# A change to a kernel

A Trainium2 kernel in raw Bass. Each change is traced through the code before it is run; then its result is given, and at the end why.

## The inputs

From the reference program:

~~~python
D_MODEL = 1024
BATCH = 1
SEQ = 2048
DEPTH = 1
CHUNK = 64
HEAD_DIM = 64
ROPE_THETA = 10000.0
NORM_EPS = 1e-6
NEG_INF = -1e30
A_Q_HEADS = 8
A_KV_HEADS = 2
A_GROUP = A_Q_HEADS // A_KV_HEADS
WINDOW = 128
A_BAND = WINDOW // CHUNK
B_HEADS = 8
B_PREV_CHUNKS = 8
B_BAND = B_PREV_CHUNKS + 1
REL_CLIP = 256
N_REL = 2 * REL_CLIP + 1
A_Q_W = A_Q_HEADS * HEAD_DIM
A_KV_W = A_KV_HEADS * HEAD_DIM
B_W = B_HEADS * HEAD_DIM
MIX_W = A_Q_W + B_W
D_IN = A_Q_W + 2 * A_KV_W + 3 * B_W
MEM_LEN = 256
X_HEADS = 4
X_HEAD_DIM = D_MODEL // X_HEADS
D_FF = -(-8 * D_MODEL // (3 * 256)) * 256
kernel_name = 'hymba_style_chunk_streaming_block'
_drawn_inputs = setup_inputs
def setup_inputs(seed: int = 0) -> dict:
    key = jax.random.key(seed)
    ks = jax.random.split(key, 24)
    f32 = jnp.float32
    def nrm(k, shape, scale):
        return jax.random.normal(k, shape, f32) * scale
    def gain(k, n):
        return 1.0 + 0.05 * jax.random.normal(k, (DEPTH, n), f32)
    x = jax.random.normal(ks[0], (BATCH, SEQ, D_MODEL), f32)
    mem = jax.random.normal(ks[1], (BATCH, MEM_LEN, D_MODEL), f32)
    offset = jax.random.randint(ks[2], (BATCH, 1), 0, 4096, dtype=jnp.int32)
    positions = (offset + jnp.arange(SEQ, dtype=jnp.int32)[None, :]).astype(jnp.int32)
    return {
        'x': x,
        'mem': mem,
        'positions': positions,
        'g_mix': gain(ks[3], D_MODEL),
        'w_in': nrm(ks[4], (DEPTH, D_MODEL, D_IN), D_MODEL ** -0.5),
        'b_in': nrm(ks[5], (DEPTH, D_IN), 0.02),
        'sinks': nrm(ks[6], (DEPTH, A_Q_HEADS), 0.5),
        'rel_bias': nrm(ks[7], (DEPTH, B_HEADS, N_REL), 0.1),
        'g_grp_a': gain(ks[8], A_Q_W),
        'g_grp_b': gain(ks[9], B_W),
        'w_out': nrm(ks[10], (DEPTH, MIX_W, D_MODEL), MIX_W ** -0.5),
        'g_cross': gain(ks[11], D_MODEL),
        'g_mem': gain(ks[12], D_MODEL),
        'w_cq': nrm(ks[13], (DEPTH, D_MODEL, D_MODEL), D_MODEL ** -0.5),
        'w_ckv': nrm(ks[14], (DEPTH, D_MODEL, 2 * D_MODEL), D_MODEL ** -0.5),
        'w_co': nrm(ks[15], (DEPTH, D_MODEL, D_MODEL), D_MODEL ** -0.5),
        'g_ffn': gain(ks[16], D_MODEL),
        'w_gate': nrm(ks[17], (DEPTH, D_MODEL, D_FF), D_MODEL ** -0.5),
        'w_up': nrm(ks[18], (DEPTH, D_MODEL, D_FF), D_MODEL ** -0.5),
        'w_down': nrm(ks[19], (DEPTH, D_FF, D_MODEL), D_FF ** -0.5),
        'g_final': 1.0 + 0.05 * jax.random.normal(ks[20], (D_MODEL,), f32),
    }
def setup_inputs(seed=0):
    import zlib
    import numpy as np
    out = dict(_drawn_inputs(seed))
    spreads = {}
    factors = {'sinks': 8.0, 'g_cross': 8.0, 'g_mem': 8.0, 'g_ffn': 8.0}
    for name, (base, spread) in spreads.items():
        noise = np.random.default_rng([zlib.crc32(name.encode()), seed]).standard_normal(out[name].shape)
        drawn = base * np.exp(spread * noise) if base else spread * noise
        out[name] = __import__('jax').numpy.asarray(drawn.astype(out[name].dtype))
    for name, factor in factors.items():
        out[name] = (out[name] * factor).astype(out[name].dtype)
    return out
~~~

## The kernel

This version passes the check below. Parts that the changes do not touch are left out, as marked.

~~~python
import math
from contextlib import ExitStack, nullcontext
import numpy as np
import concourse.bass as bass
from concourse import mybir
F32 = mybir.dt.float32
F32R = mybir.dt.float32r
I32 = mybir.dt.int32
ALU = mybir.AluOpType
ACT = mybir.ActivationFunctionType
AX = mybir.AxisListType
P = 128
D = 1024
SEQ = 2048
HALF = SEQ // 2
KT = D // P
NT = SEQ // P
HT = HALF // P
BANK = 512
HD = 64
# ... lines 21 to 25 left out
N_PAIR = 4
A_WIN, B_WIN = 2, 5
REL_CLIP = 256
N_REL = 2 * REL_CLIP + 1
MEM = 256
# ... lines 31 to 36 stand in the diff
V_HEADS = 10
N_QK = 13
EXT = 768
def split3(pe, out, l_hi, l_lo, r_hi, r_lo, first, last):
# ... lines 41 to 43 left out
def raw(ap):
    return ap.bitcast(F32)
class Room:
    def __init__(self, nc, ctx, stage, side="left"):
        self.nc, self.ctx, self.stage, self.sems, self.side = nc, ctx, stage, [], side
        ctx.callback(self.close)
        self.s_gate = self.sem("s_gate")
    def gate(self, engine):
        engine.sem_inc(self.s_gate, 1)
    def sb(self, name, shape, dt=F32):
        return self.ctx.enter_context(self.nc.sbuf_tensor(f"{self.stage}_{name}", shape, dt, side=self.side))
    def bank(self, name, n=1):
        return self.ctx.enter_context(self.nc.psum_tensor(f"{self.stage}_{name}", [P, n * BANK], F32))
    def sem(self, name):
        semaphore = self.nc.alloc_semaphore(f"{self.stage}_{name}")
        self.sems.append(semaphore)
        return semaphore
    def close(self):
        self.nc.clear_and_free_semaphores(self.sems)
        self.nc.all_engine_barrier()
RING = 2
def made(n):
    return n + 1 + RING
# ... lines 67 to 76 stand in the diff
        self.ms = room.sb("ms", [P, 2, groups])
        self.rs = room.sb("rs", [P, 2, groups])
# ... lines 79 to 85 stand in the diff
        self.s_xn = room.sem("s_xn")
        self.s_turned = room.sem("s_turned")
        self.s_hi = room.sem("s_turned_hi")
        self.s_lo = room.sem("s_turned_lo")
        self.s_power = room.sem("s_power")
# ... lines 91 to 102 left out
    def act_square(self, act, n, j, use):
        x = self.x[:, j, :]
        if use is not None:
            act.wait_ge(self.s_x[j], 16 * use + 16)
# ... lines 107 to 113 left out
    def pool_rsqrt(self, pool, n, j):
# ... lines 115 to 117 left out
        pool.tensor_scalar(self.ms[:, j, :], self.ss[:, j, :], float(self.groups) / D, EPS,
                           ALU.mult, ALU.add).then_inc(self.s_ms, 1)
# ... lines 120 to 122 left out
    def dve_scale(self, dve, n, j):
# ... lines 124 to 127 left out
        for g in range(self.groups):
            cols = slice(g * w, (g + 1) * w)
# ... lines 130 to 158 left out
class Rows:
    def __init__(self, room):
        self.x = room.sb("x", [P, 2, D])
        self.xn = room.sb("xn", [P, 2, D])
        self.junk = room.sb("junk", [P, D])
        self.ss, self.ms, self.rs = (room.sb(n, [P, 2]) for n in ("ss", "ms", "rs"))
        self.power = room.sb("power", [P, 1])
        self.turned = [room.bank(f"turned{b}") for b in range(2)]
        self.s_x = [room.sem(f"s_rows_in{j}") for j in range(2)]
        self.s_power = room.sem("s_power")
        self.s_ss = room.sem("s_ss")
        self.s_ms = room.sem("s_ms")
        self.s_rs = room.sem("s_rs")
        self.s_xn = room.sem("s_xn")
        self.s_turned = room.sem("s_turned")
        self.s_hi = room.sem("s_turned_hi")
        self.s_lo = room.sem("s_turned_lo")
    def load(self, sp, n, rows):
        if n >= 2:
            sp.wait_ge(self.s_xn, n - 1)
        sp.dma_start(self.x[:, n % 2, :], rows).then_inc(self.s_x[n % 2], 16)
# ... lines 180 to 182 left out
    def square(self, act, n):
        act.wait_ge(self.s_x[n % 2], 16 * (n // 2) + 16)
# ... lines 185 to 190 left out
    def rsqrt(self, pool, n):
# ... lines 192 to 195 left out
        pool.tensor_scalar(self.ms[:, j], self.ss[:, j], 1.0 / D, EPS, ALU.mult, ALU.add).then_inc(self.s_ms, 1)
        pool.wait_ge(self.s_ms, n + 1)
        pool.tensor_tensor(self.rs[:, j], self.ms[:, j], self.power[:, :], ALU.pow).then_inc(self.s_rs, 1)
    def scale(self, dve, n, gain):
# ... lines 200 to 202 left out
        dve.scalar_tensor_tensor(self.xn[:, n % 2, :], self.x[:, n % 2, :], self.rs[:, n % 2:n % 2 + 1], gain,
                                 ALU.mult, ALU.mult).then_inc(self.s_xn, 1)
# ... lines 205 to 219 left out
    def low(self, dve, n, lo, hi):
        for b in range(2):
            dve.wait_ge(self.s_hi, 2 * n + b + 1)
            dve.tensor_tensor(lo[:, 4 * b:4 * b + 4, :], self.turned[b][:, :].rearrange("p (k t) -> p k t", k=4),
                              raw(hi[:, 4 * b:4 * b + 4, :]), ALU.subtract).then_inc(self.s_lo, 1)
N_BLK = SEQ // BANK
BT = BANK // P
# ... lines 227 to 229 left out
class InWeights:
    def __init__(self, kept, source):
        self.source = source
        self.raw = kept.sb("wq_raw", [P, Q_SLOTS, D])
        self.hi = kept.sb("wq_hi", [P, Q_SLOTS, D], F32R)
        self.lo = kept.sb("wq_lo", [P, Q_SLOTS, D], F32R)
        self.s_in = [kept.sem(f"s_wq_in{j}") for j in range(Q_SLOTS)]
        self.s_hi = kept.sem("s_wq_hi")
        self.s_lo = kept.sem("s_wq_lo")
        self.s_acc = kept.sem("s_wq_acc")
    def load(self, sp, i):
        if i >= Q_SLOTS:
            sp.wait_ge(self.s_lo, i - Q_SLOTS + 1)
        sp.dma_start(self.raw[:, i % Q_SLOTS, :], self.source[i % Q_ITEMS]).then_inc(self.s_in[i % Q_SLOTS], 16)
    def high(self, act, i):
        act.wait_ge(self.s_in[i % Q_SLOTS], 16 * (i // Q_SLOTS) + 16)
        if i >= Q_SLOTS:
            act.wait_ge(self.s_acc, i - Q_SLOTS + 1)
        act.activation(self.hi[:, i % Q_SLOTS, :], self.raw[:, i % Q_SLOTS, :], ACT.Copy).then_inc(self.s_hi, 1)
# ... lines 249 to 252 left out
def stage_products(nc, mem, g_mem, g_cross_t, w_k, w_v, w_cq_t, w_co, m_d, n_d, x, g_mix, ident, gain_x, s_gain_x,
                   h0, weights):
    with ExitStack() as ctx:
        room = Room(nc, ctx, "prod")
        rows = Rows(room)
# ... lines 258 to 266 left out
        OUTS = 4
# ... lines 268 to 273 left out
        s_const = room.sem("s_const")
# ... lines 275 to 282 left out
        s_st = [room.sem(f"s_stored{i}") for i in range(OUTS)]
# ... lines 284 to 292 left out
        def used(n):
            part, d = divmod(n, KT)
# ... lines 295 to 318 left out
        with nc.Block() as block:
            @block.sync
            def _(sp):
                def load(n):
                    if n >= SLOTS:
                        sp.wait_ge(s_wlo, n - SLOTS + 1)
                    sp.dma_start(w_raw[:, n % SLOTS, :], source(n)).then_inc(s_w[n % SLOTS], 16)
                def store(g):
                    sp.wait_ge(s_even, out_count(group_end(g), 0))
                    sp.wait_ge(s_odd, out_count(group_end(g), 1))
                    if g < 2 * XH:
                        h, b = divmod(g, 2)
                        at = m_d.rearrange("p (k c) -> p k c", k=KT)[:, 4 * b:4 * b + 4, h * MEM:(h + 1) * MEM]
                        sp.dma_start(at, out[:, g % OUTS, :].rearrange("p (k c) -> p k c", k=4)
                                     ).then_inc(s_st[g % OUTS], 16)
                    else:
                        t = g - 2 * XH
                        sp.dma_start(n_d[:, t * D:(t + 1) * D], out[:, g % OUTS, :]).then_inc(s_st[g % OUTS], 16)
# ... lines 337 to 451 left out
            def _(pe):
# ... lines 453 to 456 left out
                for a in range(TOTAL):
# ... lines 458 to 484 left out
                    else:
# ... lines 486 to 490 left out
                        cols, mem_at = slice(c * BANK, (c + 1) * BANK), slice(mt * P, (mt + 1) * P)
# ... lines 492 to 499 left out
def stage_qkv(nc, x, ident, gain, h0, weights, b_in_t, positions, freq, rel_rev, ext_d, bias_d, qk_d, v_d):
    with ExitStack() as ctx:
        room = Room(nc, ctx, "qkv")
        rows = Rows(room)
        h1 = [room.sb(f"h1{part}", [P, KT, BANK], F32R) for part in range(2)]
        hs = (h0, h1)
        OB = 4
# ... lines 507 to 528 left out
        s_const = room.sem("s_const")
        s_ohi = room.sem("s_out_hi")
        s_olo = room.sem("s_out_lo")
        s_st = [room.sem(f"s_stored{j}") for j in range(OB)]
# ... lines 533 to 573 left out
        with nc.Block() as block:
            @block.sync
            def _(sp):
                def store(o):
                    sp.wait_ge(s_olo, o + 1)
                    b, j = divmod(o, N_OUT)
                    for part, buf in enumerate((o_hi, o_lo)):
                        sp.dma_start(qk_d[part, j, :, b * BANK:(b + 1) * BANK], raw(buf[:, o % OB, :])
                                     ).then_inc(s_st[o % OB], 16)
# ... lines 583 to 669 left out
            def _(act):
# ... lines 671 to 683 left out
                for i in range(TOTAL + 1):
# ... lines 685 to 693 left out
                    if phase == 3:
                        h, at = block_tile(t)
# ... lines 696 to 710 left out
                    else:
# ... lines 712 to 715 left out
                        for head in (0, HD):
                            for to, of in ((0, HD // 2), (HD // 2, 0)):
                                act.dma_start(swapped[head + to:head + to + HD // 2, r % 2, :],
                                              y[head + of:head + of + HD // 2, r % 3, :]).then_inc(s_swap[r % 2], 16)
# ... lines 720 to 724 left out
            def _(dve):
                dve.wait_ge(s_const, 32)
# ... lines 727 to 757 left out
                def rotate(r):
                    dve.wait_ge(s_swap[r % 2], 64 * (r // 2) + 64)
                    dve.tensor_tensor(swapped[:, r % 2, :], swapped[:, r % 2, :], sin[:, r // Q_ROT % 2, :],
                                      ALU.mult).then_inc(s_part, 1)
# ... lines 762 to 769 left out
                for i in range(TOTAL + 2):
# ... lines 771 to 780 left out
                    if kind(i) == "unrot":
                        o = unrot_out(i)
                        dve.wait_ge(s_ohi, o + 1)
                        dve.scalar_tensor_tensor(o_lo[:, o % OB, :], acc[i % ACCS][:, :], bias[:, m:m + 1],
                                                 raw(o_hi[:, o % OB, :]), ALU.add, ALU.subtract).then_inc(s_olo, 1)
                    elif kind(i) == "rot":
# ... lines 787 to 795 left out
                        dve.tensor_tensor(cos_part[:, r % 2, :], y[:, r % 3, :], cos[:, b % 2, :],
                                          ALU.mult).then_inc(s_part, 1)
# ... lines 798 to 812 left out
                    if phase == 3:
                        h, at = block_tile(t)
# ... lines 815 to 828 left out
            def _(pe):
# ... lines 830 to 836 left out
                for i in range(TOTAL):
                    b, m = divmod(i, Q_ITEMS)
                    if m == 0 and b >= 1:
                        pe.wait_ge(rows.s_lo, 2 * BT * b)
# ... lines 841 to 850 left out
                    if phase == 2:
                        rows.turn(pe, ident[:, :], t)
                    if i >= 1 and kind(i - 1) == "v":
# ... lines 854 to 857 left out
                        for q in range(BT):
                            last = pe.transpose(v_turned[v % 2][:, q * P:(q + 1) * P],
                                                vy[:, v % 2, q * P:(q + 1) * P], ident[:, :])
                        last.then_inc(s_vt, 1)
class OutWeights:
    def __init__(self, kept, source):
# ... lines 864 to 869 stand in the diff
    NB = len(UNITS_ALL)
    def is_a(u):
        return JOBS[UNITS_ALL[u][0]][0] == "a"
    def win(u):
        return A_WIN if is_a(u) else B_WIN
    def heads(u):
        return 2 if is_a(u) else 1
    def tiles(u):
        return min(UNITS_ALL[u][1] + 1, win(u))
    def width(u):
        return tiles(u) * P - (CHUNK if is_a(u) and tiles(u) == win(u) else 0)
# ... lines 881 to 896 left out
        kind, x = JOBS[J]
# ... lines 898 to 901 left out
        kind, x = JOBS[J]
        return (x % 4,) if kind == "b" else (x % 2 * 2, x % 2 * 2 + 1)
    def k_slot(J):
        kind, x = JOBS[J]
        return x % 2 if kind == "b" else x // 2
    def loads(J):
        kind, x = JOBS[J]
        return 2 if kind == "a" and x % 2 == 1 else 7
    loaded = [16 * sum(loads(j) for j in range(J % 2, J + 1, 2) if j > 0) for J in range(len(JOBS))]
    def after(engine, semaphore, value):
        if value > 0:
            engine.wait_ge(semaphore, value)
    with ExitStack() as ctx:
        room = Room(nc, ctx, "att")
        ident = room.sb("ident", [P, P])
        q_t = room.sb("q", [P, 4, SEQ], F32R)
        k_t = [room.sb(f"k{part}", [P, 2, SEQ], F32R) for part in range(2)]
# ... lines 919 to 921 left out
        sink = room.sb("sink", [P, 8])
# ... lines 923 to 935 left out
        s_const = room.sem("s_const")
        s_first = [room.sem(f"s_first{z}") for z in range(4)]
# ... lines 938 to 943 left out
        s_sink = room.sem("s_sink")
        s_t = [room.sem(f"s_turned{p}") for p in range(2)]
        s_copied = [room.sem(f"s_copied{p}") for p in range(2)]
        s_o = room.sem("s_o")
        s_den = room.sem("s_den")
        s_out = room.sem("s_out")
        s_st = [room.sem(f"s_st{j}") for j in range(2)]
        s_zero = room.sem("s_zero")
# ... lines 952 to 957 stand in the diff
            if not blocks(u, piece):
                return
            after(engine, s_o, u - 1)
            engine.wait_ge(s_t[piece], pieces_before(u + 1, piece))
# ... lines 962 to 965 left out
        with nc.Block() as block:
            @block.sync
            def _(sp):
                def load_q(J, part, cols, s_in):
                    kind, x = JOBS[J]
                    rows = slice(part * HD, (part + 1) * HD)
                    slots = q_slots(J)
                    if kind == "b":
                        sp.dma_start(raw(q_t[rows, slots[0], cols]),
                                     qk_d[part, x // 2, x % 2 * HD:(x % 2 + 1) * HD, cols]).then_inc(s_in, 16)
                    else:
# ... lines 977 to 998 stand in the diff
                        sp.wait_ge(s_max, NT * (J - 1))
                    sp.dma_start(bias[:, J % 2, :], bias_d[JOBS[J][1]]).then_inc(s_bias[J % 2], 16)
                def load_w(k):
                    if k >= 2:
# ... lines 1003 to 1009 stand in the diff
                load(1, slice(0, SEQ), slice(0, NT), s_ld[1])
                load_bias(1)
                load_w(0)
                load_w(1)
                for J in range(2, len(JOBS)):
                    sp.wait_ge(s_o, NT * (J - 1))
                    load(J, slice(0, SEQ), slice(0, NT), s_ld[J % 2])
# ... lines 1017 to 1022 stand in the diff
                pool.memset(probs_a[:, :, :], 0.0).then_inc(s_zero, 1)
                pool.memset(mask[:, :], 0.0).then_inc(s_zero, 1)
                pool.wait_ge(s_zero, 2)
# ... lines 1026 to 1028 left out
                for k in range(KT):
                    pool.wait_ge(s_win[k % 2], 16 * (k // 2) + 16)
                    pool.tensor_scalar(weight.hi[:, k, :], w_raw[:, k % 2, :], 1.0, 1.0, ALU.mult, ALU.mult
                                       ).then_inc(s_whi, 1)
                    pool.wait_ge(s_whi, k + 1)
                    pool.tensor_tensor(weight.lo[:, k, :], w_raw[:, k % 2, :], raw(weight.hi[:, k, :]), ALU.subtract
# ... lines 1035 to 1037 left out
            def _(act):
                def exps(u):
# ... lines 1040 to 1045 left out
                    for x in range(heads(u)):
                        at = slice((x + 1) * full - w, (x + 1) * full)
                        last = act.activation(probs(u, at), scores[:, u % 2, at], ACT.Exp,
                                              bias=minus[:, u % 4, x:x + 1], scale=0.125,
                                              accum_out=total[:, u % 4, x:x + 1])
                    if is_a(u):
                        last = act.activation(sink_exp[:, u % 4, :], below[:, u % 4, :], ACT.Exp, scale=0.125)
                    last.then_inc(s_exp, 1)
                def copied(out, in_):
                    return act.activation(out, in_, ACT.Copy)
                def store(pair):
                    act.wait_ge(s_out, pair_end(pair))
# ... lines 1058 to 1063 stand in the diff
                        copy(act, copied, step - 2, 0)
                    if step < NB:
# ... lines 1066 to 1086 stand in the diff
                        to = scores[:, u % 2, (x + 1) * full - w:(x + 1) * full]
                        if is_a(u):
                            head = JOBS[J][1] * 2 + x
                            add, start = mask[:, full - w:full], sink[:, head:head + 1]
# ... lines 1091 to 1111 left out
                def divide(u):
# ... lines 1113 to 1122 left out
                    if i == 0 and pair >= 2:
                        dve.wait_ge(s_st[pair % 2], 16 * (pair // 2))
                    dve.wait_ge(s_den, dens[u + 1])
                    first = 0 if is_a(u) else JOBS[J][1] % 2 * HD
                    at = out[:, pair % 2, i, first:first + n * HD].rearrange("p (h c) -> p h c", h=n)
                    dve.tensor_tensor(at, sum_o[u % 2][:, 0:n * HD].rearrange("p (h c) -> p h c", h=n),
                                      share[:, u % 4, 0:n].unsqueeze(2).to_broadcast([P, n, HD]),
                                      ALU.mult).then_inc(s_out, 1)
# ... lines 1131 to 1138 left out
            def _(pe):
                pe.wait_ge(s_ident, 2)
                def score(u):
                    J, i = UNITS_ALL[u]
                    if J == 0 and i % BT == 0:
                        pe.wait_ge(s_first[i // BT], 7 * 16)
# ... lines 1145 to 1158 left out
                def turn(u):
                    pe.wait_ge(s_exp, u + 1)
                    for piece in range(2):
# ... lines 1162 to 1164 left out
                        for z, (x, y) in enumerate(blocks(u, piece)):
                            at = (x + 1) * win(u) - tiles(u) + y
# ... lines 1167 to 1169 left out
                def values(u):
# ... lines 1171 to 1176 left out
                    for x in range(heads(u)):
                        for y in range(w):
                            first = (x * win(u) + y) * P
                            last = pe.matmul(sum_o[u % 2][:, x * HD:(x + 1) * HD],
                                             turned_sb[:, u % 2, first:first + P],
                                             v_t[:, k_slot(J), i + 1 - w + y, :], start=y == 0, stop=y == w - 1)
                    last.then_inc(s_o, 1)
                for step in range(NB + 3):
                    if step < NB:
                        score(step)
                    if 2 <= step < NB + 2:
                        turn(step - 2)
                    if step >= 3:
                        values(step - 3)
def over_pairs(engine, pairs, body):
    with engine.Fori(0, pairs - 1) as i:
        body(i, True)
# ... lines 1194 to 1203 stand in the diff
        res = room.sb("res", [P, 2, D])
        out = room.sb("out", [P, 2, D])
        acc = [room.bank(f"acc{i}") for i in range(4)]
        s_ident = room.sem("s_ident")
# ... lines 1208 to 1210 left out
        s_st = [room.sem(f"s_st{j}") for j in range(2)]
        s_m = room.sem("s_m")
        s_mhi = room.sem("s_m_hi")
        PAIRS = NT // 2
        assert PAIRS == KT
        with nc.Block() as block:
            @block.sync
# ... lines 1218 to 1226 stand in the diff
                            sp.wait_ge(norm.s_xn, made(n))
                            sp.dma_start(norm.x[:, j, :], rows_of(mix_d, n + 2)).then_inc(norm.s_x[j], 16)
                        sp.wait_ge(s_sum, n * 2 + 2 + 4)
                        sp.dma_start(rows_of(x2_d, n), out[:, j, :]).then_inc(s_st[j], 16)
                        if more:
                            sp.dma_start(res[:, j, :], rows_of(x, n + 2)).then_inc(s_res[j], 16)
                over_pairs(sp, PAIRS, pair)
                for j in range(2):
                    sp.wait_ge(s_st[j], 16 * PAIRS + 16)
            @block.gpsimd
            def _(pool):
                make_identity(room, pool, ident, s_ident)
                norm.start_pool(pool)
                with pool.Fori(0, PAIRS) as i:
# ... lines 1241 to 1244 left out
                    pool.tensor_tensor(m_sb[1][:, bass.ds(i, 1), :].rearrange("p a c -> p (a c)"), m_raw,
                                       raw(m_sb[0][:, bass.ds(i, 1), :]).rearrange("p a c -> p (a c)"),
                                       ALU.subtract).then_inc(s_mlo, 1)
                pool.wait_ge(s_mlo, PAIRS)
            @block.scalar
            def _(act):
# ... lines 1251 to 1257 left out
                for part in range(2):
                    k = slice(part * KT // 2, (part + 1) * KT // 2)
                    act.dma_start(raw(m_sb[1][:, k, :].rearrange("p k c -> p (k c)")),
                                  m_d[:, k.start * D:k.stop * D]).then_inc(s_m, 16)
# ... lines 1262 to 1271 left out
            def _(dve):
                norm.start_dve(dve)
                dve.sem_inc(s_sum, 4)
                for j in range(2):
                    dve.sem_inc(s_st[j], 16)
# ... lines 1277 to 1281 left out
                def pair(i, more):
                    for j in range(2):
# ... lines 1284 to 1287 left out
                        dve.wait_ge(s_st[j], 16 * i + 16)
                        for b in range(2):
                            cols = slice(b * BANK, (b + 1) * BANK)
# ... lines 1291 to 1295 left out
            def _(pe):
# ... lines 1297 to 1299 left out
                norm.pe_turn(pe, ident[:, :], 0, 0)
                def pair(i, more):
                    for j in range(2):
                        n = i * 2 + j
                        pe.wait_ge(norm.s_lo, n * 2 + 2 + RING)
                        for b in range(2):
                            cols = slice(b * BANK, (b + 1) * BANK)
                            pe.wait_ge(s_sum, n * 2 + b + 1)
                            for k in range(KT):
                                last = split3(pe, acc[j * 2 + b][:, :], m_hi[:, j, k, :], m_lo[:, j, k, :],
                                              weight.hi[:, k, cols], weight.lo[:, k, cols],
                                              k == 0, k == KT - 1)
                            last.then_inc(s_acc, 1)
# ... lines 1313 to 1325 stand in the diff
        pt_hi = room.sb("pt_hi", [P, KT, P], F32R)
        pt_lo = room.sb("pt_lo", [P, KT, P], F32R)
        xn = room.sb("xn", [P, D])
        h = room.sb("h", [P, 2, KT, P])
        mixed = room.sb("mixed", [P, 4, KT // 2, P])
        junk2, junk3 = (room.sb(n, [P, D]) for n in ("junk2", "junk3"))
        gain = room.sb("gain", [P, D])
# ... lines 1333 to 1338 left out
        turned = [[room.bank(f"turned{r}{b}") for b in range(2)] for r in range(2)]
        s_ident = room.sem("s_ident")
        s_power = room.sem("s_power")
        s_gain = room.sem("s_gain")
# ... lines 1343 to 1349 stand in the diff
        s_ss2 = room.sem("s_ss2")
        s_ms2 = room.sem("s_ms2")
        s_rq = room.sem("s_rq")
        s_s = room.sem("s_scores")
# ... lines 1354 to 1369 left out
        s_stx = [room.sem(f"s_x3_stored{j}") for j in range(XB)]
        s_mixed = room.sem("s_mixed")
        s_sth = room.sem("s_h_stored")
        order = [("x2", 0)]
        for n in range(NT + 2):
            order += [("x3", n - 2)] * (n >= 2) + [("x2", n + 1)] * (n + 1 < NT) + [("p", n)] * (n < NT)
        place = {what: i for i, what in enumerate(order)}
        with nc.Block() as block:
            @block.sync
            def _(sp):
                def load(n):
                    j = n % XB
                    if n >= XB:
# ... lines 1383 to 1396 stand in the diff
                        sp.wait_ge(s_h, 2 * t + 2)
                        half, at = t // 2 // UNITS, slice(t // 2 % UNITS * P, (t // 2 % UNITS + 1) * P)
                        def put(q, tile):
                            sp.dma_start(t_d[q, half].rearrange("p (k c) -> p k c", k=KH)[:, :, at], tile
# ... lines 1401 to 1409 left out
                    if n < NT:
                        sp.wait_ge(s_x3, 2 * n + 2)
                        sp.dma_start(rows_of(x3_d, n), x[:, n % XB, :]).then_inc(s_stx[n % XB], 16)
                    if n >= 1 and n - 1 + XB < NT:
                        load(n - 1 + XB)
                for j in range(XB):
                    sp.wait_ge(s_stx[j], 16 * len(range(j, NT, XB)))
                sp.wait_ge(s_sth, 7 * 16 * NT // 2)
            @block.gpsimd
            def _(pool):
# ... lines 1420 to 1443 left out
                def ffn_factor(n):
# ... lines 1445 to 1448 left out
                    pool.tensor_scalar(ms3[:, j], ss3[:, j], 1.0 / D, EPS, ALU.mult, ALU.add).then_inc(s_ms3, 1)
# ... lines 1450 to 1469 left out
            def _(act):
                def square_x2(n):
                    act.wait_ge(s_x[n % XB], 16 * (n // XB) + 16)
# ... lines 1473 to 1523 left out
                def n_high(k):
                    act.wait_ge(s_n[k // 2], 16)
                    act.activation(n_sb[0][:, k, :], raw(n_sb[1][:, k, :]), ACT.Copy).then_inc(s_nhi, 1)
# ... lines 1527 to 1547 left out
            def _(dve):
                dve.wait_ge(s_gain, 16)
                def x2_low(n):
                    r = place["x2", n] % 2
                    for b in range(2):
                        dve.wait_ge(s_xhi, 2 * n + b + 1)
                        dve.tensor_tensor(xt_lo[:, 4 * b:4 * b + 4, :],
                                          turned[r][b][:, :].rearrange("p (k t) -> p k t", k=4),
                                          raw(xt_hi[:, 4 * b:4 * b + 4, :]), ALU.subtract).then_inc(s_xlo, 1)
# ... lines 1557 to 1580 left out
                def residual(n):
                    for b in range(2):
                        cols = slice(b * BANK, (b + 1) * BANK)
# ... lines 1584 to 1607 left out
            def _(pe):
# ... lines 1609 to 1625 left out
                def scores(n):
# ... lines 1627 to 1629 left out
                    for b in range(2):
                        if n >= 1:
                            pe.wait_ge(s_exp, XH * n - 2 + 2 * b)
                        cols = slice(b * BANK, (b + 1) * BANK)
# ... lines 1634 to 1647 left out
                def outputs(n):
                    pe.wait_ge(s_plo, 2 * n + 2)
                    for b in range(2):
                        if n >= 1:
                            pe.wait_ge(s_x3, 2 * n - 1 + b)
                        cols = slice(b * BANK, (b + 1) * BANK)
# ... lines 1654 to 1681 left out
N_PROD = 7
FP = FT // 2
HALVES = 2
N_UNIT = HALVES * UNITS
def stage_gate_up(nc, t_d, w_gate, w_up, a_d):
    kinds = ("gate", "up")
    source = {"gate": w_gate, "up": w_up}
    with ExitStack() as ctx:
        room = Room(nc, ctx, "gu")
# ... lines 1691 to 1716 left out
        s_st = room.sem("s_stored")
# ... lines 1718 to 1744 left out
        with nc.Block() as block:
            @block.sync
            def _(sp):
                def load(kp):
                    pair, kind = divmod(kp, 2)
                    if kp >= 2:
                        sp.wait_ge(s_wlo_a, len(PLAIN) * (kp - 1))
                        sp.wait_ge(s_wlo_s, len(SUMS) * (kp - 1))
                    f = pair % FP * 2
                    for j in range(2):
                        sp.dma_start(w_raw[:, kp % 2, j, :], source[kinds[kind]][f + j]).then_inc(s_w[kp % 2], 16)
                def put_t(hf, q, z):
                    cols = slice(z * D, (z + 1) * D)
# ... lines 1758 to 1763 left out
                def store(pair):
                    sp.wait_ge(s_a, 4 * pair + 4)
                    hf, pr = divmod(pair, FP)
                    def put(q, tile):
                        sp.dma_start(a_d[q, hf * UNITS:(hf + 1) * UNITS, :, pr * P:(pr + 1) * P].rearrange(
                            "u p c -> p u c"), tile.rearrange("p (u c) -> p u c", u=UNITS)).then_inc(s_st, 16)
                    put(0, a[:, 0, :])
                    put(1, a[:, 1, :])
                    put(4, a[:, 2, :])
                    sp.wait_ge(s_mix, 4 * pair + 4)
                    for i, q in enumerate((5, 3, 2, 6)):
                        put(q, a_mix[:, i, :])
# ... lines 1776 to 1819 left out
            def _(act):
# ... lines 1821 to 1828 left out
                def t_high(hf, q):
                    for z in range(2):
                        cols = slice(z * D, (z + 1) * D)
# ... lines 1832 to 1866 left out
            def _(dve):
# ... lines 1868 to 1871 left out
                def t_low(hf, q):
                    for z in range(2):
                        cols = slice(z * D, (z + 1) * D)
# ... lines 1875 to 1968 left out
def stage_down(nc, a_d, x3_d, w_down, g_final, out_d):
# ... lines 1970 to 1972 left out
    with ExitStack() as ctx:
        room = Room(nc, ctx, "down")
# ... lines 1975 to 1984 left out
        gain = room.sb("gain", [P, D])
# ... lines 1986 to 2008 left out
        s_out = room.sem("s_out")
# ... lines 2010 to 2028 left out
        with nc.Block() as block:
# ... lines 2030 to 2126 left out
            def _(act):
# ... lines 2128 to 2140 left out
                def a_high(e):
# ... lines 2142 to 2144 left out
                    act.activation(a_hi[:, e % RA, :], raw(a_lo[:, e % RA, :]), ACT.Copy).then_inc(s_ahi, 1)
# ... lines 2146 to 2170 left out
            def _(dve):
# ... lines 2172 to 2180 left out
                def add(e):
# ... lines 2182 to 2187 left out
                    for odd, c, sign in INTO[ORDER[p]]:
                        part = y[:, token_tile(u, odd), c * BANK:(c + 1) * BANK]
                        if sign > 0:
                            dve.tensor_tensor(part, acc[e % 8][:, :], part, ALU.add).then_inc(s_sum, 1)
                        else:
                            dve.tensor_tensor(part, part, acc[e % 8][:, :], ALU.subtract).then_inc(s_sum, 1)
# ... lines 2194 to 2217 left out
            def _(pe):
                for e in range(GROUPS):
# ... lines 2220 to 2223 left out
                    for pr in range(FP):
# ... lines 2225 to 2230 left out
                        at = slice(pr * P, (pr + 1) * P)
# ... lines 2232 to 2239 left out
def build(nc, a, out):
    def scratch(name, shape):
        return nc.dram_tensor(name, shape, F32, kind="Internal").ap()
    ext_d = scratch("ext_d", [2, P, 4 * EXT])
    bias_d = scratch("bias_d", [8, P, B_WIN * P])
    m_d, n_d = scratch("m_d", [P, KT * D]), scratch("n_d", [P, KT * D])
    qk_d = scratch("qk_d", [2, N_QK, P, SEQ])
    v_d = scratch("v_d", [V_HEADS, P, NT, HD])
    mix_d, x2_d, x3_d = (scratch(n, [SEQ, D]) for n in ("mix_d", "x2_d", "x3_d"))
    t_d = scratch("t_d", [N_PROD, HALVES, P, KH * BANK])
    a_d = scratch("a_d", [N_PROD, N_UNIT, P, FP * P])
    with ExitStack() as ctx:
        kept = Room(nc, ctx, "front")
        h0 = [kept.sb(f"h0{part}", [P, KT, BANK], F32R) for part in range(2)]
        weights = InWeights(kept, a["w_in"])
        ident = kept.sb("ident", [P, P])
        gain = kept.sb("gain", [P, D])
        s_gain = kept.sem("s_gain")
        stage_products(nc, a["mem"], a["g_mem"], a["g_cross_t"], a["w_xk"], a["w_xv"], a["w_cq_t"], a["w_co"],
                       m_d, n_d, a["x"], a["g_mix"], ident, gain, s_gain, h0, weights)
        stage_qkv(nc, a["x"], ident, gain, h0, weights, a["b_in"], a["positions"], a["freq"], a["rel_rev"],
                  ext_d, bias_d, qk_d, v_d)
    with ExitStack() as outer:
        with ExitStack() as ctx:
            weight = OutWeights(Room(nc, ctx, "wout", "right"), a["w_out"])
            stage_attention(nc, qk_d, v_d, mix_d, bias_d, a["sinks"], weight)
# ... lines 2266 to 2273 stand in the diff
    rows, cols = w.shape
    w = w.reshape(rows // P, P, cols // width, width).transpose(2, 1, 0, 3)
    return w.reshape(cols // width, P, rows // P * width)
def kernel(**inputs):
# ... lines 2278 to 2282 left out
    qa, ka, va, qb, kb, vb = (slice(e - w, e) for e, w in zip(ends, (A_Q, A_KV, A_KV, B_W, B_W, B_W)))
    def ordered(w):
        return np.concatenate([w[..., s] for s in (qb, kb, va, vb, qa, ka)], axis=-1)
    step = np.arange(HD // 2, dtype=np.float32) * np.float32(2.0 / HD)
# ... lines 2287 to 2296 left out
        "g_ffn": a["g_ffn"], "w_gate": by_tile(a["w_gate"][0], P), "w_up": by_tile(a["w_up"][0], P),
# ... lines 2298 to 2307 left out
~~~

## The check

Each version is built for the chip and then run in the instruction-level simulator with its race detector on. The run must end, and the outputs must be finite and agree with the reference within bounds. A version can fail by a data race, a semaphore race, a deadlock, NaN or inf, wrong values, a read of memory that it has not written, or a refusal by the build. The simulator fills memory that was never written with NaN and refuses most reads of bytes that still belong to an earlier tile.

## Change 1, to the kernel above

~~~diff
--- before.py
+++ after.py
@@ -31,6 +31,7 @@
 MT = MEM // P
 XH, XD = 4, 256
 KH = KT // 2
+XB = 5
 UNITS = 4
 FF = 2816
 FT = FF // P
@@ -67,10 +68,10 @@
 def free(n):
     return n + 1
 class Norm:
-    def __init__(self, room, groups=1, x=None):
+    def __init__(self, room, groups, x, s_x):
         self.room = room
         self.groups = groups
-        self.x = room.sb("x", [P, 2, D]) if x is None else x
+        self.x = x
         self.xn = room.sb("xn", [P, 2, D])
         self.gain = room.sb("gain", [P, D])
         self.ss = room.sb("ss", [P, 2, groups])
@@ -79,7 +80,7 @@
         self.power = room.sb("power", [P, groups])
         self.turned = [room.bank(f"turned{b}") for b in range(2)]
         self.s_gain = room.sem("s_gain")
-        self.s_x = [room.sem(f"s_x{j}") for j in range(2)]
+        self.s_x = s_x
         self.s_ss = room.sem("s_ss")
         self.s_ms = room.sem("s_ms")
         self.s_rs = room.sem("s_rs")
@@ -864,6 +865,8 @@
         self.source = source
         self.hi = kept.sb("w_hi", [P, KT, D], F32R)
         self.lo = kept.sb("w_lo", [P, KT, D], F32R)
+        self.rows = kept.sb("rows", [P, 2, D])
+        self.s_rows = [kept.sem(f"s_rows_in{j}") for j in range(2)]
 def stage_attention(nc, qk_d, v_d, mix_d, bias_d, sinks8, weight):
     JOBS = [("b", h) for h in range(8)] + [("a", pp) for pp in range(N_PAIR)]
     UNITS_ALL = [(J, i) for J in range(len(JOBS)) for i in range(NT)]
@@ -952,6 +955,13 @@
         s_win = [room.sem(f"s_w_in{j}") for j in range(2)]
         s_whi = room.sem("s_w_hi")
         s_wlo = room.sem("s_w_lo")
+        def load_k(engine, J, cols, s_in):
+            kind, x = JOBS[J]
+            tile, head = (4 + x // 2, x % 2) if kind == "b" else (N_QK - 1, x // 2)
+            for part in range(2):
+                for copy_at in (slice(0, HD), slice(HD, P)):
+                    engine.dma_start(raw(k_t[part][copy_at, k_slot(J), cols]),
+                                     qk_d[part, tile, head * HD:(head + 1) * HD, cols]).then_inc(s_in, 16)
         def probs(u, columns):
             return (probs_a if is_a(u) else probs_b)[:, u % 4, columns]
         def copy(engine, instruction, u, piece):
@@ -977,22 +987,16 @@
                         sp.dma_start(raw(q_t[rows, slots[0]:slots[1] + 1, cols]),
                                      qk_d[part, Q_UNROT + x, :, cols].rearrange("(h r) t -> r h t", h=2)
                                      ).then_inc(s_in, 16)
-                def load_k(J, part, copy_at, cols, s_in):
-                    kind, x = JOBS[J]
-                    tile, head = (4 + x // 2, x % 2) if kind == "b" else (N_QK - 1, x // 2)
-                    sp.dma_start(raw(k_t[part][copy_at, k_slot(J), cols]),
-                                 qk_d[part, tile, head * HD:(head + 1) * HD, cols]).then_inc(s_in, 16)
                 def load_v(J, at, s_in):
                     kind, x = JOBS[J]
                     sp.dma_start(v_t[:, k_slot(J), at, :], v_d[2 + x if kind == "b" else x // 2, :, at, :]
                                  ).then_inc(s_in, 16)
-                def load(J, cols, at, s_in):
+                def load(J, cols, at, s_in, keys=True):
                     for part in range(2):
                         load_q(J, part, cols, s_in)
                     if loads(J) == 7:
-                        for part in range(2):
-                            for copy_at in (slice(0, HD), slice(HD, P)):
-                                load_k(J, part, copy_at, cols, s_in)
+                        if keys:
+                            load_k(sp, J, cols, s_in)
                         load_v(J, at, s_in)
                 def load_bias(J):
                     if J >= 2:
@@ -1003,7 +1007,7 @@
                         sp.wait_ge(s_wlo, k - 1)
                     sp.dma_start(w_raw[:, k % 2, :], weight.source[k]).then_inc(s_win[k % 2], 16)
                 for z in range(4):
-                    load(0, slice(z * BANK, (z + 1) * BANK), slice(z * BT, (z + 1) * BT), s_first[z])
+                    load(0, slice(z * BANK, (z + 1) * BANK), slice(z * BT, (z + 1) * BT), s_first[z], keys=False)
                     if z == 0:
                         load_bias(0)
                 sp.dma_start(sink[:, :], sinks8.to_broadcast([P, 8])).then_inc(s_const, 16)
@@ -1017,6 +1021,10 @@
                     if J < 8:
                         load_bias(J)
                         load_w(J)
+                sp.wait_ge(s_st[0], 16 * N_PAIR)
+                sp.wait_ge(s_st[1], 16 * N_PAIR)
+                for j in range(2):
+                    sp.dma_start(weight.rows[:, j, :], rows_of(mix_d, j)).then_inc(weight.s_rows[j], 16)
             @block.gpsimd
             def _(pool):
                 make_identity(room, pool, ident, s_ident)
@@ -1058,6 +1066,13 @@
                     cols = A_Q + pair * P if pair < N_PAIR else (pair - N_PAIR) * P
                     act.dma_start(mix_d[:, cols:cols + P].rearrange("(i p) c -> p i c", p=P),
                                   out[:, pair % 2, :, :]).then_inc(s_st[pair % 2], 16)
+                def store_last(z):
+                    act.wait_ge(s_out, NB - (1 - z) * HT)
+                    cols = (N_PAIR - 1) * P
+                    act.dma_start(mix_d[z * HALF:(z + 1) * HALF, cols:cols + P].rearrange("(i p) c -> p i c", p=P),
+                                  out[:, 1, z * HT:(z + 1) * HT, :]).then_inc(s_st[1], 16)
+                for z in range(4):
+                    load_k(act, 0, slice(z * BANK, (z + 1) * BANK), s_first[z])
                 store_at = {pair_end(pair) + 6: pair for pair in range(2 * N_PAIR - 1)}
                 for step in range(NB + 2):
                     if step >= 2:
@@ -1066,21 +1081,23 @@
                         exps(step)
                     if step in store_at:
                         store(store_at[step])
-                store(2 * N_PAIR - 1)
-                for j in range(2):
-                    act.wait_ge(s_st[j], 16 * N_PAIR)
+                    if step == NB - HT + 4:
+                        store_last(0)
+                store_last(1)
+                act.wait_ge(s_st[0], 16 * N_PAIR)
+                act.wait_ge(s_st[1], 16 * N_PAIR + 16)
             @block.vector
             def _(dve):
-                dve.wait_ge(s_const, 16)
-                dve.tensor_scalar(sink[:, :], sink[:, :], 8.0, None, ALU.mult).then_inc(s_sink, 1)
-                dve.wait_ge(s_sink, 1)
                 def maxima(u):
                     J, i = UNITS_ALL[u]
                     full, w = win(u) * P, width(u)
                     if i == 0 and not is_a(u):
                         dve.wait_ge(s_bias[J % 2], 16 * (J // 2) + 16)
-                    if i == 0 and is_a(u):
+                    if i == 0 and J == 8:
                         dve.wait_ge(s_zero, 4)
+                        dve.wait_ge(s_const, 16)
+                        dve.tensor_scalar(sink[:, :], sink[:, :], 8.0, None, ALU.mult).then_inc(s_sink, 1)
+                        dve.wait_ge(s_sink, 1)
                     after(dve, s_exp, u - 1)
                     dve.wait_ge(s_s, u + 1)
                     for x in range(heads(u)):
@@ -1194,10 +1211,10 @@
     body(pairs - 1, False)
 def rows_of(tensor, n):
     return tensor[n * P:(n + 1) * P, :] if isinstance(n, int) else tensor[bass.ds(n * P, P), :]
-def stage_mix(nc, mix_d, gain, x, weight, x2_d, m_sb, s_mlo, m_d):
+def stage_mix(nc, mix_d, gain, x, weight, x2_d, m_sb, s_mlo, m_d, x2, s_x2):
     with ExitStack() as ctx:
         room = Room(nc, ctx, "mix")
-        norm = Norm(room, groups=2)
+        norm = Norm(room, 2, weight.rows, weight.s_rows)
         ident = room.sb("ident", [P, P])
         m_hi = room.sb("m_hi", [P, 2, KT, P], F32R)
         m_lo = room.sb("m_lo", [P, 2, KT, P], F32R)
@@ -1218,9 +1235,13 @@
             def _(sp):
                 sp.dma_start(norm.gain[:, :], gain.to_broadcast([P, D])).then_inc(norm.s_gain, 16)
                 for j in range(2):
-                    sp.dma_start(norm.x[:, j, :], rows_of(mix_d, j)).then_inc(norm.s_x[j], 16)
                     sp.dma_start(res[:, j, :], rows_of(x, j)).then_inc(s_res[j], 16)
                 def pair(i, more):
+                    if not more:
+                        sp.wait_ge(s_st[0], 16 * 3 + 16)
+                        sp.wait_ge(s_st[1], 16 * 2 + 16)
+                        for n in range(XB):
+                            sp.dma_start(x2[:, n, :], rows_of(x2_d, n)).then_inc(s_x2[n], 16)
                     for j in range(2):
                         n = i * 2 + j
                         if more:
@@ -1313,13 +1334,11 @@
                             if b == 0 and (more or j == 0):
                                 norm.pe_turn(pe, ident[:, :], n + 1, (j + 1) % 2)
                 over_pairs(pe, PAIRS, pair)
-def stage_cross(nc, x2_d, m_sb, s_mlo, n_d, g_ffn, x3_d, t_d):
+def stage_cross(nc, x2_d, x, s_x, m_sb, s_mlo, n_d, g_ffn, x3_d, t_d):
     with ExitStack() as ctx:
         room = Room(nc, ctx, "cross")
-        XB = 5
         ident = room.sb("ident", [P, P])
         n_sb = [room.sb(f"n{part}", [P, KT, D], F32R) for part in range(2)]
-        x = room.sb("x", [P, XB, D])
         xt_hi = room.sb("xt_hi", [P, KT, P], F32R)
         xt_lo = room.sb("xt_lo", [P, KT, P], F32R)
         probs = room.sb("probs", [P, XH, MEM])
@@ -1343,7 +1362,6 @@
         s_n = [room.sem(f"s_n_in{c}") for c in range(4)]
         s_nhi = room.sem("s_n_hi")
         s_nlo = room.sem("s_n_lo")
-        s_x = [room.sem(f"s_x_in{j}") for j in range(XB)]
         s_xt = room.sem("s_x2_turned")
         s_xhi = room.sem("s_x2_turned_hi")
         s_xlo = room.sem("s_x2_turned_lo")
@@ -1383,14 +1401,10 @@
                         sp.wait_ge(s_stx[j], 16 * (n // XB))
                         sp.wait_ge(s_xn, n - XB + 1)
                     sp.dma_start(x[:, j, :], rows_of(x2_d, n)).then_inc(s_x[j], 16)
-                load(0)
-                load(1)
                 sp.dma_start(gain[:, :], g_ffn.to_broadcast([P, D])).then_inc(s_gain, 16)
                 for c in range(4):
                     sp.dma_start(raw(n_sb[1][:, 2 * c:2 * c + 2, :].rearrange("p k c -> p (k c)")),
                                  n_d[:, 2 * c * D:2 * (c + 1) * D]).then_inc(s_n[c], 16)
-                for n in range(2, XB):
-                    load(n)
                 for n in range(NT + 2):
                     if n >= 2:
                         t = n - 2
@@ -2266,8 +2280,10 @@
             kept = Room(nc, outer, "kept")
             m_sb = [kept.sb(f"m{part}", [P, KT, D], F32R) for part in range(2)]
             s_mlo = kept.sem("s_m_lo")
-            stage_mix(nc, mix_d, a["g_grp"], a["x"], weight, x2_d, m_sb, s_mlo, m_d)
-        stage_cross(nc, x2_d, m_sb, s_mlo, n_d, a["g_ffn"], x3_d, t_d)
+            x2 = kept.sb("x2", [P, XB, D])
+            s_x2 = [kept.sem(f"s_x2_in{j}") for j in range(XB)]
+            stage_mix(nc, mix_d, a["g_grp"], a["x"], weight, x2_d, m_sb, s_mlo, m_d, x2, s_x2)
+        stage_cross(nc, x2_d, x2, s_x2, m_sb, s_mlo, n_d, a["g_ffn"], x3_d, t_d)
     stage_gate_up(nc, t_d, a["w_gate"], a["w_up"], a_d)
     stage_down(nc, a_d, x3_d, a["w_down"], a["g_final"], out)
 def by_tile(w, width):
~~~

### Trace

1. The hunks, in order:
   - `XB = 5` becomes global.
   - `Norm` takes its `x` tile and `s_x` from outside.
   - `OutWeights` gains `rows` [P,2,D] and `s_rows[0..1]`.
   - Attention: `load_k` moves to stage scope and takes an engine. The job 0 key loads move from sync to scalar, on `s_first[z]`.
   - Sync ends with waits on `s_st[0]`, `s_st[1]` and two loads of `mix_d` rows into `weight.rows`.
   - Scalar gets `store_last(0)` and `store_last(1)`, both on `s_st[1]`, and new final waits.
   - The vector scaling of `sink` moves to job 8.
   - Mix: `Norm` uses `weight.rows`; its first two loads go; the last pair loads five `x2_d` tiles into `x2` with `s_x2`.
   - Cross: `x` and `s_x` come in as arguments; the five first loads go.
   - `build`: `x2` and `s_x2` are allocated in `kept`.

2. `Norm`: is another caller left with the old signature? The only call printed is `Norm(room, 2, weight.rows, weight.s_rows)`. `dve_scale` and `act_square` use `self.x[:, j, :]`, and the shape [P,2,D] matches. That closes.

3. Space in mix, in bytes per partition. `w_hi` and `w_lo` take 65536 and `rows` 8192. `m_sb` takes 65536 and `x2` 20480. `xn` is 8192, `gain` 4096, `m_hi` and `m_lo` 16384 together, `res` 8192, `out` 8192, `ident` 512. The sum is 205312 plus small statistics tiles. The Trainium skill gives about 208 KiB usable, 212992, so roughly 7.5 KiB remain. Cross only sees its tile move to `kept`. Attention gains 8192 on the right side, and its full total cannot be formed from the printed lines.

4. `load_k` on scalar. Per z, sync issues two `load_q` and one `load_v`; scalar issues 2 parts × 2 copies = 4. The total is 7, and PE waits `s_first[i // BT] >= 7 * 16`. Can the wait pass with one load missing? Only 112 is ever added to that semaphore, so 112 means all seven have landed, whichever queue issued them. Job 2 overwrites K slot 0 only after `s_o >= NT`, when PE has finished job 0. Scalar issues the four groups before its first step with no wait in front, so no cycle forms.

5. `sink`. The wait on `s_const` and the scaling now stand in `maxima` at `i == 0 and J == 8`. Jobs 0 to 7 are kind "b" and take the `bias` path. The first read, `sink[:, head:head + 1]`, comes later in that same `maxima` call, after `s_sink >= 1`. Jobs 9 to 11 follow on the same engine. `s_zero >= 4` was seen at job 8. That closes.

6. Final stores. NB = 12 × 16 = 192 and HT = 8. `store_at` covers pairs 0 to 6. Pair 7 goes in halves: `store_last(0)` at step 188 after `s_out >= 184`, units 176 to 183 being tokens 0 to 1023; `store_last(1)` after the loop with `s_out >= 192`. Columns `(N_PAIR - 1) * P` = 384 agree with `(pair - N_PAIR) * P` for pair 7. Could scalar stall at step 188? It has already issued the exps up to 188 and the copies to 186, which unit 183 needs, so the wait can be met.

7. Values of `s_st`. On `s_st[0]`, pairs 0, 2, 4, 6 give 64. On `s_st[1]`, pairs 1, 3, 5 give 48, half 0 gives 64, half 1 gives 80. Vector, at pair 7, i = 0, waits `s_st[1] >= 16 * 3` = 48, so pair 5 has landed before the halves are issued. Scalar's own last waits, 64 and 80, are full totals.

8. Sync's `sp.wait_ge(s_st[1], 16 * N_PAIR)` asks for 64, out of an eventual 80. It means "half 0 has landed", because the next lines read rows 0 to 255 of `mix_d`, which half 0 writes in columns 384 to 511. Is half 0 complete before half 1 is issued? Between the two `dma_start` calls scalar runs steps 189 to 193 and waits `s_out >= 192`. `s_out` comes from vector's divides of units 184 to 191, and those wait on `s_den` and, only at `i == 0`, on `s_st`. For pair 7 that is unit 176, before half 0 exists. Nothing on PE, vector or scalar waits on `s_st[1] >= 64` before half 1 goes out.

9. Does a queue order the two? Both are issued from scalar, but the Trainium skill's DMA page states that completion is not FIFO per issuing engine, and that two DMAs in flight sharing one semaphore can let a wait for the earlier one pass on the later one's engine increments. Each half runs on up to 16 engines adding 1 each. With 48 in place, half 0 may have given 10 and half 1 may have given 6, and 64 is met with part of half 0 missing. The two rows would then be read before columns 384 to 511 are written. The wait at 64 can therefore be met by different increments, and sync's reads are not truly ordered behind half 0.

10. Comparison with `s_st[0]`: the wait for 64 is the full total, and pair 4's store is behind vector's wait at pair 6. No ambiguity there.

11. Mix, last pair: sync waits `s_st[0] >= 64` and `s_st[1] >= 48`. Vector presets 16 each, so these mean three even stores (rows 0, 2, 4) and two odd (1, 3), which are exactly the five tiles. Can increments mix here? Vector waits `s_st[j] >= 16 * i + 16` before refilling `out`, so each slot has one store in flight. By pair 7 sync has seen pair 6's sums, hence 112. That closes.

12. Cross: `s_x2[n]` gets 16 from mix for n = 0 to 4; `load(5)` goes to slot 0 and makes 32, matching `16 * (n // XB) + 16` in `square_x2`. `kept` closes with `outer`, after cross. `weight.s_rows` lives until `ctx` closes, after mix. In mix, `s_rows[j]` begins with 16 from attention, and row n + 2 follows behind `made(n)`.

13. Weighing: counts, lifetimes and space hold elsewhere. The fault is sync's wait on `s_st[1]` at 64 while two unordered stores both increment that semaphore. This exists on every schedule as a missing order, whichever transfer finishes first. A possible stale read of `mix_d` is its consequence. The forecast is a failure reported as a semaphore race, with a data race on `mix_d` the next likeliest name for it.

Verdict before the run: it fails with a semaphore race (chance of passing: 10 in 100).

### Result

The version failed with a semaphore race.

~~~text
SemaphoreRace: Activation (I-7276) increments semaphore 127:att_s_st1 from 64 to 80 and is not ordered after SP (I-5668)'s wait for it >= 64, which can be met by Activation (I-7238) (incremented it to 64) and also by this update: on hardware the wait may pass after either.
~~~

## Trying a fix

Step 9 found this fault: I-5668 is SP's wait for `s_st[1] >= 64`, I-7238 is `store_last(0)` and I-7276 is `store_last(1)`, going to 80. A repair needs a separate count for the second half; waiting for 80 would give up the early row loads.

~~~diff
--- before.py
+++ after.py
@@ -956,4 +956,5 @@
         s_whi = room.sem("s_w_hi")
         s_wlo = room.sem("s_w_lo")
+        s_last = room.sem("s_last")
         def load_k(engine, J, cols, s_in):
             kind, x = JOBS[J]
@@ -1071,5 +1072,5 @@
                     cols = (N_PAIR - 1) * P
                     act.dma_start(mix_d[z * HALF:(z + 1) * HALF, cols:cols + P].rearrange("(i p) c -> p i c", p=P),
-                                  out[:, 1, z * HT:(z + 1) * HT, :]).then_inc(s_st[1], 16)
+                                  out[:, 1, z * HT:(z + 1) * HT, :]).then_inc(s_last if z else s_st[1], 16)
                 for z in range(4):
                     load_k(act, 0, slice(z * BANK, (z + 1) * BANK), s_first[z])
@@ -1086,5 +1087,6 @@
                 store_last(1)
                 act.wait_ge(s_st[0], 16 * N_PAIR)
-                act.wait_ge(s_st[1], 16 * N_PAIR + 16)
+                act.wait_ge(s_st[1], 16 * N_PAIR)
+                act.wait_ge(s_last, 16)
             @block.vector
             def _(dve):
~~~

Pairs 1, 3, 5 and half 0 bring `s_st[1]` to exactly 64, so SP's wait now counts every increment it ever gets. Half 1 alone raises `s_last` to 16, and scalar waits for both before the stage ends. Half 1 writes rows 1024 to 2047, apart from the rows SP reads. One more semaphore is taken and no tile. The remaining risk is a second fault in the mix or cross handover, whose counts agree as printed but rest partly on lines left out. Chance of passing: 85 in 100.

The patched version passed the check.

The run confirms that giving half 1 its own `s_last` removes the semaphore race and brings no other fault in the check; the patched version was not run on a chip. A separate count is one repair, not the only one, as the text before the run has it: a wait on scalar for `s_st[1] >= 64` before half 1 is issued would order half 1's increment after the ones that sync counts (not run). The patch cures the fault and adds no order beyond need: sync still loads `weight.rows` after half 0 alone, and the rest of the change stays. It gives up one semaphore. The printed lines show no other place to mend. The hunks of change 1 passed together, none tested alone.

## Why change 1 failed

The deciding rule is that, for DMA increments, a wait for a count is safe against an increment it did not count only where that increment is ordered after the wait, or after the increments that were counted. The DMA page of the Trainium skill gives the basis in completion order. A chip can therefore be harmed: sync could read rows 0 to 255 of `mix_d` before columns 384 to 511 are written (not run). Before the change pair 7 was one store, and vector's reuse wait kept the stores on `s_st[1]` apart.

The trace in hindsight. The forecast was right, by the real cause. Steps 8 and 9 decided it: the wait at 64, and no wait on `s_st[1]` between the two halves. Recounted and holding: 48, 64 and 80; steps 188 to 193; units 176 to 183 and 184 to 191; 205312 bytes in mix's printed tiles. Step 10's wording is turned round: it is pair 6's store that stands behind vector's wait at pair 6, `s_st[0] >= 48`, which covers pair 4's store. Step 2 counted only printed callers and named `dve_scale`, whose use of `self.x` stands in no printed line, step 3 counted only printed tiles, and step 8 leaned on partly left-out PE and vector code. The result confirms the missing order but not which consequence would show on a chip. The patched version, which closes the possible stale `mix_d` read of steps 9 and 13, also shows that the space and the other moved loads hold in the check.

To carry over. When an engine waits for a count on a semaphore that a further DMA also increments, as after a store is split in two, check that the further increment is ordered after the wait or after the increments that the wait counts, or give it its own semaphore; issue order on one queue gives neither order.
